# Computing the low-order weight residual on the Vector engine alone, and reducing the GpSimd program to row loads, mask adds, one memset and one router residual

A Trainium2 kernel in raw Bass, reviewed for correctness before it was run.

## The reference

~~~python
import jax, jax.numpy as jnp
from jax import lax
import numpy as np
D_MODEL = 1024
BATCH = 1
SEQ = 256
DEPTH = 2
GRID_W = 64
NA_HEADS = 8
NA_HEAD_DIM = 64
NA_WIDTH = NA_HEADS * NA_HEAD_DIM
NA_KH_MAX = 8
NA_KW = 16
FN_GROUPS = 8
FN_GROUP_DIM = 64
FN_WIDTH = FN_GROUPS * FN_GROUP_DIM
LRU_BLOCKS = 8
LRU_BLOCK_DIM = 64
LRU_WIDTH = LRU_BLOCKS * LRU_BLOCK_DIM
LRU_C = 8.0
CONV_W = 4
CONV_PAD_LEFT = 2
N_BRANCH = 3
BRANCH_WIDTH = 512
SPLITS = [NA_WIDTH, 2 * NA_WIDTH, 3 * NA_WIDTH, 3 * NA_WIDTH + FN_WIDTH,
          3 * NA_WIDTH + FN_WIDTH + LRU_WIDTH, 3 * NA_WIDTH + FN_WIDTH + 2 * LRU_WIDTH]
IN_COLS = 3 * NA_WIDTH + FN_WIDTH + 2 * LRU_WIDTH + N_BRANCH * D_MODEL
D_FF = 3 * D_MODEL
N_EXPERTS = 8
TOP_K = 2
D_FF_EXPERT = D_FF // TOP_K
N_DENSE = (DEPTH + 1) // 2
N_MOE = DEPTH // 2
RMS_EPS = 1e-6
kernel_name = 'hybrid_na_fnet_rglru_moe_encoder'
def rms_norm(x, g):
    xf = x.astype(jnp.float32)
    y = xf * lax.rsqrt(jnp.mean(xf * xf, axis=-1, keepdims=True) + RMS_EPS)
    return (y * g.astype(jnp.float32)).astype(x.dtype)
def neighbourhood_attention(q, k, v, rpb, rows):
    b, s, _ = q.shape
    kh = min(NA_KH_MAX, rows)
    def to_grid(t):
        return t.reshape(b, rows, GRID_W, NA_HEADS, NA_HEAD_DIM).transpose(0, 3, 1, 2, 4)
    qg, kg, vg = to_grid(q), to_grid(k), to_grid(v)
    cols = np.arange(GRID_W)
    col_start = np.clip(cols - NA_KW // 2, 0, GRID_W - NA_KW)
    col_idx = col_start[:, None] + np.arange(NA_KW)[None, :]
    col_off = col_idx - cols[:, None] + (NA_KW - 1)
    rpb_c = rpb.astype(jnp.float32)[:, :, col_off]
    scale = NA_HEAD_DIM ** -0.5
    def one_row(r):
        rs = jnp.clip(r - kh // 2, 0, rows - kh)
        k_band = lax.dynamic_slice_in_dim(kg, rs, kh, axis=2)
        v_band = lax.dynamic_slice_in_dim(vg, rs, kh, axis=2)
        q_row = lax.dynamic_index_in_dim(qg, r, axis=2, keepdims=False)
        k_win = k_band[:, :, :, col_idx, :]
        v_win = v_band[:, :, :, col_idx, :]
        row_off = rs + jnp.arange(kh) - r + (NA_KH_MAX - 1)
        bias = jnp.take(rpb_c, row_off, axis=1).transpose(0, 2, 1, 3)
        scores = jnp.einsum('bhcd,bhicjd->bhcij', q_row, k_win,
                            preferred_element_type=jnp.float32) * scale + bias[None]
        p = jax.nn.softmax(scores.reshape(b, NA_HEADS, GRID_W, kh * NA_KW), axis=-1)
        p = p.reshape(scores.shape).astype(v.dtype)
        return jnp.einsum('bhcij,bhicjd->bhcd', p, v_win)
    out = lax.map(one_row, jnp.arange(rows))
    return out.transpose(1, 0, 3, 2, 4).reshape(b, s, NA_WIDTH)
def fourier_mix(u):
    b, s, _ = u.shape
    ug = u.astype(jnp.float32).reshape(b, s, FN_GROUPS, FN_GROUP_DIM)
    f = jnp.fft.fft2(ug, axes=(1, 3), norm='ortho').real
    return f.reshape(b, s, FN_WIDTH).astype(u.dtype)
def centred_depthwise_conv(u, w, bias):
    s = u.shape[1]
    up = jnp.pad(u, ((0, 0), (CONV_PAD_LEFT, CONV_W - 1 - CONV_PAD_LEFT), (0, 0)))
    y = up[:, 0:s] * w[0]
    for t in range(1, CONV_W):
        y = y + up[:, t:t + s] * w[t]
    return y + bias
def block_diag(u, w, bias):
    b, s, _ = u.shape
    ub = u.reshape(b, s, LRU_BLOCKS, LRU_BLOCK_DIM)
    return jnp.einsum('bsnc,ncd->bsnd', ub, w).reshape(b, s, LRU_WIDTH) + bias
def rg_lru_direction(u, wa, ba, wx, bx, lam, reverse):
    s = u.shape[1]
    uf = u.astype(jnp.float32)
    r = jax.nn.sigmoid(block_diag(u, wa, ba).astype(jnp.float32))
    i = jax.nn.sigmoid(block_diag(u, wx, bx).astype(jnp.float32))
    log_a = -LRU_C * r * jax.nn.softplus(-lam.astype(jnp.float32))
    a = jnp.exp(log_a)
    mult = jnp.sqrt(-jnp.expm1(2.0 * log_a))
    first = s - 1 if reverse else 0
    mult = jnp.where((jnp.arange(s) == first)[None, :, None], jnp.ones_like(mult), mult)
    bterm = mult * i * uf
    def combine(c1, c2):
        a1, b1 = c1
        a2, b2 = c2
        return a1 * a2, a2 * b1 + b2
    _, h = lax.associative_scan(combine, (a, bterm), axis=1, reverse=reverse)
    return h
def recurrent_branch(u_x, u_gate, conv_w, conv_b, wa, ba, wx, bx, lam):
    c = centred_depthwise_conv(u_x, conv_w, conv_b)
    h = (rg_lru_direction(c, wa[0], ba[0], wx[0], bx[0], lam[0], False)
         + rg_lru_direction(c, wa[1], ba[1], wx[1], bx[1], lam[1], True))
    return (h * jax.nn.gelu(u_gate.astype(jnp.float32))).astype(u_x.dtype)
def hybrid_mixer(xn, rows, w_in, b_in, rpb, conv_w, conv_b, wa, ba, wx, bx, lam, w_branch, w_out):
    b, s, d = xn.shape
    proj = xn @ w_in + b_in
    q, k, v, u_f, u_x, u_g, gates = jnp.split(proj, SPLITS, axis=-1)
    y_a = neighbourhood_attention(q, k, v, rpb, rows)
    y_b = fourier_mix(u_f)
    y_c = recurrent_branch(u_x, u_g, conv_w, conv_b, wa, ba, wx, bx, lam)
    br = jnp.stack([y_a, y_b, y_c], axis=2)
    y_br = jnp.einsum('bskc,kcd->bskd', br, w_branch)
    g = jax.nn.sigmoid(gates.astype(jnp.float32)).reshape(b, s, N_BRANCH, d)
    merged = jnp.sum(g * y_br.astype(jnp.float32), axis=2).astype(xn.dtype)
    return merged @ w_out
def swiglu(x, w_gu, w_down):
    g, u = jnp.split(x @ w_gu, 2, axis=-1)
    return (jax.nn.silu(g) * u) @ w_down
def moe_swiglu(x, w_router, w_gu, w_down):
    b, s, d = x.shape
    xt = x.reshape(b * s, d)
    logits = (xt @ w_router).astype(jnp.float32)
    top_v, top_i = lax.top_k(logits, TOP_K)
    top_w = jax.nn.softmax(top_v, axis=-1)
    comb = jnp.sum(jax.nn.one_hot(top_i, N_EXPERTS, dtype=jnp.float32) * top_w[..., None], axis=1)
    y = jnp.zeros((b * s, d), jnp.float32)
    for e in range(N_EXPERTS):
        y = y + comb[:, e:e + 1] * swiglu(xt, w_gu[e], w_down[e]).astype(jnp.float32)
    return y.astype(x.dtype).reshape(b, s, d)
def setup_inputs(seed: int = 0) -> dict:
    key = jax.random.key(seed)
    ks = jax.random.split(key, 24)
    f32 = jnp.float32
    def nrm(kk, shape, scale):
        return jax.random.normal(kk, shape, f32) * scale
    a_c = jax.random.uniform(ks[11], (DEPTH, 2, LRU_WIDTH), f32, 0.9, 0.999)
    a_base = a_c ** (1.0 / LRU_C)
    lru_lambda = jnp.log(a_base) - jnp.log1p(-a_base)
    return {
        'x': nrm(ks[0], (BATCH, SEQ, D_MODEL), 1.0),
        'norm_mix_g': 1.0 + nrm(ks[1], (DEPTH, D_MODEL), 0.02),
        'w_in': nrm(ks[2], (DEPTH, D_MODEL, IN_COLS), D_MODEL ** -0.5),
        'b_in': nrm(ks[3], (DEPTH, IN_COLS), 0.02),
        'na_rpb': nrm(ks[4], (DEPTH, NA_HEADS, 2 * NA_KH_MAX - 1, 2 * NA_KW - 1), 0.02),
        'conv_w': nrm(ks[5], (DEPTH, CONV_W, LRU_WIDTH), CONV_W ** -0.5),
        'conv_b': nrm(ks[6], (DEPTH, LRU_WIDTH), 0.02),
        'lru_wa': nrm(ks[7], (DEPTH, 2, LRU_BLOCKS, LRU_BLOCK_DIM, LRU_BLOCK_DIM), LRU_BLOCK_DIM ** -0.5),
        'lru_ba': nrm(ks[8], (DEPTH, 2, LRU_WIDTH), 0.02),
        'lru_wx': nrm(ks[9], (DEPTH, 2, LRU_BLOCKS, LRU_BLOCK_DIM, LRU_BLOCK_DIM), LRU_BLOCK_DIM ** -0.5),
        'lru_bx': nrm(ks[10], (DEPTH, 2, LRU_WIDTH), 0.02),
        'lru_lambda': lru_lambda,
        'w_branch': nrm(ks[12], (DEPTH, N_BRANCH, BRANCH_WIDTH, D_MODEL), BRANCH_WIDTH ** -0.5),
        'w_out': nrm(ks[13], (DEPTH, D_MODEL, D_MODEL), D_MODEL ** -0.5),
        'norm_ffn_g': 1.0 + nrm(ks[14], (DEPTH, D_MODEL), 0.02),
        'ffn_w_gu': nrm(ks[15], (N_DENSE, D_MODEL, 2 * D_FF), D_MODEL ** -0.5),
        'ffn_w_down': nrm(ks[16], (N_DENSE, D_FF, D_MODEL), D_FF ** -0.5),
        'router_w': nrm(ks[17], (N_MOE, D_MODEL, N_EXPERTS), D_MODEL ** -0.5),
        'moe_w_gu': nrm(ks[18], (N_MOE, N_EXPERTS, D_MODEL, 2 * D_FF_EXPERT), D_MODEL ** -0.5),
        'moe_w_down': nrm(ks[19], (N_MOE, N_EXPERTS, D_FF_EXPERT, D_MODEL), D_FF_EXPERT ** -0.5),
        'final_g': 1.0 + nrm(ks[20], (D_MODEL,), 0.02),
    }
def reference(x, norm_mix_g, w_in, b_in, na_rpb, conv_w, conv_b, lru_wa, lru_ba, lru_wx, lru_bx,
              lru_lambda, w_branch, w_out, norm_ffn_g, ffn_w_gu, ffn_w_down, router_w, moe_w_gu,
              moe_w_down, final_g):
    rows = x.shape[1] // GRID_W
    h = x
    for l in range(DEPTH):
        xn = rms_norm(h, norm_mix_g[l])
        h = h + hybrid_mixer(xn, rows, w_in[l], b_in[l], na_rpb[l], conv_w[l], conv_b[l],
                             lru_wa[l], lru_ba[l], lru_wx[l], lru_bx[l], lru_lambda[l],
                             w_branch[l], w_out[l])
        xn = rms_norm(h, norm_ffn_g[l])
        if l % 2 == 0:
            h = h + swiglu(xn, ffn_w_gu[l // 2], ffn_w_down[l // 2])
        else:
            h = h + moe_swiglu(xn, router_w[l // 2], moe_w_gu[l // 2], moe_w_down[l // 2])
    return rms_norm(h, final_g)
_drawn_inputs = setup_inputs
def setup_inputs(seed=0):
    import zlib
    import numpy as np
    out = dict(_drawn_inputs(seed))
    spreads = {}
    factors = {'na_rpb': 14.599, 'lru_ba': 26.001, 'lru_bx': 7.631, 'final_g': 8.692}
    for name, (base, spread) in spreads.items():
        noise = np.random.default_rng([zlib.crc32(name.encode()), seed]).standard_normal(out[name].shape)
        drawn = base * np.exp(spread * noise) if base else spread * noise
        out[name] = __import__('jax').numpy.asarray(drawn.astype(out[name].dtype))
    for name, factor in factors.items():
        out[name] = (out[name] * factor).astype(out[name].dtype)
    return out
~~~

## The kernel before

This version passed the check below.

Parts that the change does not touch are left out, as marked.

~~~python
import math
from contextlib import ExitStack
import numpy as np
import concourse.bass as bass
from concourse import mybir
F32 = mybir.dt.float32
F32R = mybir.dt.float32r
U32 = mybir.dt.uint32
I32 = mybir.dt.int32
ALU = mybir.AluOpType
ACT = mybir.ActivationFunctionType
AX_X = mybir.AxisListType.X
GELU_C = math.sqrt(2 / math.pi)
P = 128
SEQ, D = 256, 1024
TT = SEQ // P
KC = D // P
GRID_W = 64
ROWS = SEQ // GRID_W
HEADS, HD = 8, 64
KH_MAX, KW = 8, 16
BR = 512
BC = BR // P
IN_COLS = 3 * BR + BR + 2 * BR + 3 * D
D_FF = 3 * D
E, FE = 8, D_FF // 2
SCALE = HD ** -0.5
EPS = 1e-6
NEG = -1e30
BT_SLOTS = ROWS + 2
UNIT = 1024
RAW = 6
RAW_MOE = 18
RH = 4
CUT, CUT_MOE = 512, 704
AHEAD = RH - 1
UF, UX, Q, K, V, UG = 3, 4, 0, 1, 2, 5
GROUPS = [UF, UX, Q, K, V, UG] + list(range(6, 12))
GATE0 = 6
U_IN = 4 * len(GROUPS)
BRANCHES = [(dg, k) for dg in range(2) for k in (1, 2, 0)]
U_BR = 2 * len(BRANCHES)
U_OUT = KC
U_MIX = U_IN + U_BR + U_OUT
FF_STEPS = D_FF // 512
U_FF = 12 * FF_STEPS
FE_STEPS = FE // 512
U_EX = 12 * FE_STEPS
BASE_MIX = [0, U_MIX + U_FF]
BASE_FF = U_MIX
BASE_MOE = 2 * U_MIX + U_FF
AT_F1, AT_F2, AT_LF, AT_LB, AT_GELU, AT_ATT = 8, 12, 16, 25, 34, 28
AT_CONV = 9
AT_MASK = (14, 16, 18, 20)
UNITS_ATT = [(hp, t) for hp in range(HEADS // 2) for t in range(TT)]
NA = len(UNITS_ATT)
C_ID, C_TRI, C_ONE, C_IOTA, C_CC, C_MASK, C_DFT, C_I8 = 0, 128, 256, 384, 640, 896, 960, 1472
C_COLS = 1480
FIRST_SLOTS = 128
def constants():
    c = np.zeros((P, C_COLS), np.float32)
    i = np.arange(P)
    c[:, C_ID:C_ID + P] = np.eye(P)
    c[:, C_TRI:C_TRI + P] = i[:, None] < i[None, :]
    c[:, C_ONE:C_ONE + P] = 1.0
    c[:, C_IOTA:C_IOTA + P] = np.where(i < FIRST_SLOTS, i, -1)
    c[:, C_IOTA + P:C_IOTA + 2 * P] = FIRST_SLOTS + i
    ang = 2 * np.pi * ((i[:, None] * i[None, :]) % HD) / HD
    same = (i[:, None] // HD) == (i[None, :] // HD)
# ... lines 70 to 84 left out
def build(nc, x, norm_mix_g, w_in, b_in, rpb, conv_w, conv_b, lru_wa, lru_ba, lru_wx, lru_bx,
          lru_lambda, w_branch, w_out, norm_ffn_g, ffn_w_gu, ffn_w_down, router_w, moe_w_gu,
          moe_w_down, final_g, consts, out):
    with ExitStack() as ctx:
        def sb(name, shape, dt=F32):
            return ctx.enter_context(nc.sbuf_tensor(name, shape, dt))
        def sem(name):
            return ctx.enter_context(nc.semaphore(name))
# ... lines 93 to 109 left out
        W = BC * SEQ
        N_BIAS, N_UX = HEADS * BT_SLOTS * GRID_W, BC * (SEQ + 4)
# ... lines 112 to 132 left out
        ps = ctx.enter_context(nc.psum_tensor("ps", [P, 8, 512], F32))
# ... lines 134 to 138 left out
        NB = IN_COLS // P
        O_CW = 2 * NB
        O_CB = O_CW + 2 * 4 * BC
        O_BA = O_CB + 2 * BC
        O_BX = O_BA + 4 * BC
        O_LAM = O_BX + 4 * BC
        N_COL = O_LAM + 4 * BC
        O_SP, O_NSP, O_HBA, O_HBX, O_BQ, O_GB = 0, 16, 32, 48, 64, 72
# ... lines 147 to 157 left out
        wtop = small[:, 152:168].rearrange("p (t e) -> p t e", t=TT)
        cnt = small[:, 168:176]
        cmax = small[:, 176:177]
        slot_w = small[:, 177:178]
        idxf = small[:, 180:184].rearrange("p (t e) -> p t e", t=TT)
        xg_h = xh[:, 0:4, :].rearrange("p c s -> p (c s)")
        xg_l = xl[:, 0:4, :].rearrange("p c s -> p (c s)")
        ys_h = xh[:, 4:8, :].rearrange("p c s -> p (c s)")
        ys_l = xl[:, 4:8, :].rearrange("p c s -> p (c s)")
        yhf = yh[:, :, :].rearrange("p c s -> p (c s)")
        ylf = yl[:, :, :].rearrange("p c s -> p (c s)")
        xhf = xh[:, :, :].rearrange("p c s -> p (c s)")
        xlf = xl[:, :, :].rearrange("p c s -> p (c s)")
        raw_full = [sem(f"raw_full{i}") for i in range(RAW)]
        mix_full = [sem(f"mix_full{i}") for i in range(RAW_MOE - RAW)]
        hi_done, lo_dve, lo_pool, unit_used = sem("hi_done"), sem("lo_dve"), sem("lo_pool"), sem("unit_used")
        ident_in, const_in, vec_in, rw_in = sem("ident_in"), sem("const_in"), sem("vec_in"), sem("rw_in")
        x_in = [sem(f"x_in{t}") for t in range(TT)]
        bias_in, wlru_in, row_in = sem("bias_in"), sem("wlru_in"), sem("row_in")
        vec_t, col_ok, lam_act, col2_ok, zeroed = sem("vec_t"), sem("col_ok"), sem("lam_act"), sem("col2_ok"), sem("zeroed")
        eps_ok, bias_ok = sem("eps_ok"), sem("bias_ok")
        h_ready, squares, rms_ok, normed = sem("h_ready"), sem("squares"), sem("rms_ok"), sem("normed")
        xt_ps, xh_ok, xl_ok, acc_first = sem("xt_ps"), sem("xh_ok"), sem("xl_ok"), sem("acc_first")
        evac_a, evac_d = sem("evac_a"), sem("evac_d")
        f1_ps, ut_a, ut_d, f2_ps, yb_full, yb_h, yb_l = sem("f1_ps"), sem("ut_a"), sem("ut_d"), sem("f2_ps"), sem("yb_full"), sem("yb_h"), sem("yb_l")
        conv_ok, lru_ps, lru_tanh, lru_dec, mult_in, mult_ok, scanned = (
            sem("conv_ok"), sem("lru_ps"), sem("lru_tanh"), sem("lru_dec"), sem("mult_in"), sem("mult_ok"), sem("scanned"))
        gelu_in, gelu_t, yc_ok, yc_h, yc_l = sem("gelu_in"), sem("gelu_t"), sem("yc_ok"), sem("yc_h"), sem("yc_l")
        s_ps, s_max, p_exp, p_norm, pt_ps, pt_ok, av_ps, ya_h, ya_l = (
            sem("s_ps"), sem("s_max"), sem("p_exp"), sem("p_norm"), sem("pt_ps"), sem("pt_ok"), sem("av_ps"), sem("ya_h"), sem("ya_l"))
        merged, mh_ok, ml_ok = sem("merged"), sem("mh_ok"), sem("ml_ok")
# ... lines 189 to 197 left out
        ACT_EVACS = [g not in (UF, V) for g in GROUPS] + [False] * len(BRANCHES)
        DVE_EVACS = [g < GATE0 for g in GROUPS] + [True] * len(BRANCHES)
        def group_end(l, n):
            return BASE_MIX[l] + (4 * (n + 1) if n < len(GROUPS) else U_IN + 2 * (n + 1 - len(GROUPS)))
        def evacs(which, l, n):
            return l * sum(which) + sum(which[:n + 1])
        def ff_count(p, e, s):
            return 2 * FF_STEPS + E * FE_STEPS * p + FE_STEPS * e + s + 1
        def at_count(p, s):
            return E * FE_STEPS * p + s + 1
        def place(u):
            if u < BASE_MOE:
                return raw[:, u % RAW, :], raw_full[u % RAW], 16 * (u // RAW + 1)
            turn, j = (u - BASE_MOE) // RAW_MOE, (u - BASE_MOE) % RAW_MOE
            if j < RAW:
                return raw[:, (BASE_MOE + j) % RAW, :], raw_full[(BASE_MOE + j) % RAW], 16 * ((BASE_MOE + j) // RAW + turn + 1)
            return mix[:, UNIT * (j - RAW):UNIT * (j - RAW + 1)], mix_full[j - RAW], 16 * (turn + 1)
        block = ctx.enter_context(nc.Block())
        @block.sync
        def _(sp):
            def load(base, k, src, i=0, per=0):
                u = base + k
                ring = RAW_MOE if u >= BASE_MOE else RAW
                dst, arrived, _ = place(u)
                if u >= ring:
                    sp.wait_ge(lo_dve, i * per + (u - ring + 1))
                    sp.wait_ge(lo_pool, i * per + (u - ring + 1))
                sp.dma_start(dst.rearrange("p (k n) -> p k n", k=src.shape[1]), src).then_inc(arrived, 16)
            def square(w, r, c):
                return w[256 * r:256 * r + 256, 512 * c:512 * c + 512].rearrange("(k p) n -> p k n", p=P)
            def wide(w, r):
                return w[P * r:P * r + P, :].rearrange("(k p) n -> p k n", p=P)
            def load_tables(l, k):
                if 0 <= k < 4:
                    g, hh = k // 2, k % 2
                    w = (lru_wa, lru_wx)[g]
                    for d in range(2):
                        sp.dma_start(wlru[hh * HD:(hh + 1) * HD, d, g, :, :],
                                     w[l, d, hh::2, :, :].rearrange("m c o -> c m o")).then_inc(wlru_in, 16)
                elif 4 <= k < 4 + HEADS:
                    hd = k - 4
                    for r in range(2):
# ... lines 240 to 243 left out
            def load_vectors():
                sp.dma_start(rows_in[0:2 * NB, 0, :], b_in.rearrange("l (j p) -> (l j) p", p=P)).then_inc(vec_in, 16)
                r = 0
                for src, n in ((conv_w.rearrange("l t (m p) -> (l t m) p", p=P), O_CB - O_CW),
# ... lines 248 to 250 left out
                               (lru_lambda.rearrange("l d (m p) -> (l d m) p", p=P), 4 * BC)):
                    sp.dma_start(rows_in[r:r + n, 1, :], src).then_inc(vec_in, 16)
                    r += n
                sp.dma_start(cst[:, P:], consts[:, P:]).then_inc(const_in, 16)
                sp.dma_start(rw[:, :, :], router_w[0].rearrange("(c p) e -> p c e", p=P)).then_inc(rw_in, 16)
            def mixer(l):
                if l:
                    sp.wait_ge(s_max, NA * l)
                    sp.wait_ge(lru_ps, 2 * l)
                k = 0
                for g in GROUPS:
# ... lines 262 to 271 left out
                for r in range(U_OUT):
                    load(BASE_MIX[l], k, wide(w_out[l], r))
                    k += 1
            def dense():
                gu, down = ffn_w_gu[0], ffn_w_down[0]
                for r in range(4):
                    load(BASE_FF, r, square(gu, r, 0))
                for r in range(4):
                    load(BASE_FF, 4 + r, square(gu, r, FF_STEPS))
                with sp.Fori(0, FF_STEPS - 1) as i:
                    for half in range(2):
                        for r in range(4):
                            c = (i + (1 + half * FF_STEPS)) * 512
                            src = gu[256 * r:256 * r + 256, bass.ds(c, 512)].rearrange("(k p) n -> p k n", p=P)
                            load(BASE_FF + 8, 4 * half + r, src, i, 12)
                    for r in range(4):
                        src = down[bass.ds(i * 512 + r * P, P), :].rearrange("(k p) n -> p k n", p=P)
                        load(BASE_FF + 8, 8 + r, src, i, 12)
                for r in range(4):
                    load(BASE_FF, U_FF - 4 + r, wide(down, 4 * (FF_STEPS - 1) + r))
            def experts(p):
                base = BASE_MOE + p * E * U_EX
                if p == 0:
                    sp.wait_ge(lo_dve, BASE_MOE)
                    sp.wait_ge(lo_pool, BASE_MOE)
                with sp.Fori(0, E) as e:
                    k = 0
                    gu, dn = moe_w_gu[0, e], moe_w_down[0, e]
                    for what, s in (("gu", 0), ("gu", 1), ("dn", 0), ("gu", 2), ("dn", 1), ("dn", 2)):
                        if what == "gu":
                            for c in (s, FE_STEPS + s):
                                for r in range(4):
                                    load(base, k, square(gu, r, c), e, U_EX)
                                    k += 1
                        else:
                            for r in range(4):
                                load(base, k, wide(dn, 4 * s + r), e, U_EX)
                                k += 1
            sp.dma_start(h[:, 0, :], x[0, 0:P, :]).then_inc(x_in[0], 16)
            sp.dma_start(cst[:, 0:P], consts[:, 0:P]).then_inc(ident_in, 16)
            sp.dma_start(h[:, 1, :], x[0, P:2 * P, :]).then_inc(x_in[1], 16)
            mixer(0)
            dense()
            mixer(1)
            experts(0)
            sp.wait_ge(cnt_ok, 1)
            most = sp.value_load(cnt_i[0:1, 0:1], min_val=0, max_val=SEQ)
            with sp.If(most > FIRST_SLOTS):
                experts(1)
            for t in range(TT):
                sp.wait_ge(out_ok, t + 1)
                sp.dma_start(out[0, t * P:(t + 1) * P, :], hn[:, t, :]).then_inc(stored, 16)
            sp.wait_ge(stored, 16 * TT)
        @block.gpsimd
        def _(pool):
            def lo(base, k, i=0, per=0):
                u = base + k
                cut = CUT_MOE if base >= BASE_MOE else CUT
                pool.wait_ge(hi_done, i * per + (u + 1))
                pool.tensor_tensor(w_lo[:, u % RH, cut:], place(u)[0][:, cut:],
                                   w_hi[:, u % RH, cut:].bitcast(F32), ALU.subtract).then_inc(lo_pool, 1)
            def load_row(src, offset, read=None, count=0):
                if read is not None:
                    pool.wait_ge(read, count)
                pool.dma_start(row[:, :], bass.AP(src.tensor, offset, [[0, P], [1, D]])).then_inc(row_in, 16)
            def mask_tables(l, hp):
                pool.wait_ge(const_in, 16)
                pool.wait_ge(bias_in, 16 * 2 * (HEADS * l + 2 * hp + 2))
                n = 2 * BT_SLOTS
                m = cst[:, C_MASK:C_MASK + GRID_W].unsqueeze(1).to_broadcast([P, n, GRID_W])
                pool.tensor_tensor(bias_t[:, n * hp:n * hp + n, :], bias_t[:, n * hp:n * hp + n, :], m,
                                   ALU.add).then_inc(bias_ok, 1)
            def mixer(l):
                for k in range(U_MIX):
                    if k == 3:
                        load_row(b_in, l * IN_COLS + 2 * BR, normed, 2 * TT * (2 * l + 1))
                    if k in AT_MASK:
                        mask_tables(l, AT_MASK.index(k))
                    if k == 28:
                        load_row(norm_ffn_g, l * D, evac_d, evacs(DVE_EVACS, l, GROUPS.index(V)))
                    lo(BASE_MIX[l], k)
            def dense():
                for k in range(8):
                    lo(BASE_FF, k)
                load_row(norm_mix_g, D, normed, 2 * TT * 2)
                with pool.Fori(0, FF_STEPS - 1) as i:
                    for k in range(12):
                        lo(BASE_FF + 8, k, i, 12)
                for k in range(4):
                    lo(BASE_FF + U_FF - 4, k)
            def experts(p):
                with pool.Fori(0, E) as e:
                    for k in range(U_EX):
                        lo(BASE_MOE + p * E * U_EX, k, e, U_EX)
            load_row(norm_mix_g, 0)
            pool.memset(ux_t[:, :, :], 0.0).then_inc(zeroed, 1)
            mixer(0)
            dense()
            mixer(1)
            load_row(final_g, 0, normed, 2 * TT * 4)
            pool.wait_ge(hnh_ok, 1)
            pool.tensor_tensor(ylf[:, 0:D], gflat[:, 0:D], yhf[:, 0:D].bitcast(F32),
                               ALU.subtract).then_inc(hnl_pool, 1)
            experts(0)
            pool.wait_ge(cnt_ok, 1)
            most = pool.value_load(cnt_i[0:1, 0:1], min_val=0, max_val=SEQ)
            with pool.If(most > FIRST_SLOTS):
                experts(1)
        @block.scalar
        def _(act):
            links = [0]
            def link(ins):
                links[0] += 1
                ins.then_inc(act_link, 1)
                act.wait_ge(act_link, links[0])
            def hi(base, k, i=0, per=0):
                u = base + k
                ring = RAW_MOE if u >= BASE_MOE else RAW
                src, arrived, count = place(u)
                act.wait_ge(arrived, 16 * (per // ring) * i + count)
                if u >= RH:
                    act.wait_ge(unit_used, i * per + (u - RH + 1))
                act.activation(w_hi[:, u % RH, :], src, ACT.Copy).then_inc(hi_done, 1)
            def norm(n):
                if n == 0:
# ... lines 397 to 411 left out
            def mixer(l):
                B = BASE_MIX[l]
# ... lines 414 to 424 left out
                for k in range(U_MIX):
# ... lines 426 to 435 left out
                    if k <= U_IN and k % 4 == 0 and n >= 0 and ACT_EVACS[n]:
                        g = GROUPS[n]
                        act.wait_ge(unit_used, group_end(l, n))
                        b0 = 2 * (n % 2)
                        bc = l * NB + 4 * g
# ... lines 441 to 517 left out
                    if j >= 4 and j % 2 == 0 and j - 3 < NA:
                        hp = (j - 3) // 2
                        act.wait_ge(av_ps, NA * l + j - 2)
                        act.activation(yh[:, hp, :], ps[:, 6, 0:SEQ], ACT.Copy).then_inc(ya_h, 1)
                    for dg in range(2):
                        if k == U_IN + 6 * (dg + 1) + 1:
                            for b in range(2):
                                act.wait_ge(merged, 4 * l + 2 * dg + b + 1)
                                at = 1024 * dg + 512 * b
                                act.activation(xhf[:, at:at + 512], gflat[:, at:at + 512],
                                               ACT.Copy, scale=0.5).then_inc(mh_ok, 1)
            def step_hi(n, dst, i=0, per=0):
                for b in range(2):
                    act.wait_ge(prod_ok, 2 * i * per + (2 * n - 1 + b))
                    act.activation(dst[:, 512 * b:512 * b + 512], prod_t[:, 512 * b:512 * b + 512],
                                   ACT.Copy).then_inc(ah_ok, 1)
            def dense():
                B = BASE_FF
# ... lines 536 to 539 left out
                def silu(n, g_end, i=0):
                    act.wait_ge(unit_used, i * 12 + g_end)
                    if n > 1:
                        act.wait_ge(prod_ok, 2 * i + 2 * (n - 1))
# ... lines 544 to 548 left out
                with act.Fori(0, FF_STEPS - 1) as i:
                    for k in range(12):
                        hi(B + 8, k, i, 12)
                        if k == 2:
                            act.wait_ge(unit_used, i * 12 + (B + 8))
                            step_hi(1, yhf[:, 0:1024], i, 1)
                        if k == 7:
# ... lines 556 to 560 left out
            def experts(p):
                B = BASE_MOE + p * E * U_EX
                def silu(e, s):
                    act.wait_ge(unit_used, e * U_EX + (B + (4, 12, 24)[s]))
                    act.wait_ge(prod_ok, e * FE_STEPS + (ff_count(p, 0, s) - 1))
                    act.activation(silu_t[:, 0:512], ps[:, 2 * (s % 2), :], ACT.Silu).then_inc(silu_ok, 1)
# ... lines 567 to 573 left out
                def rows_hi(n, e):
                    act.wait_ge(unit_used, e * U_EX + (B + (E * U_EX if n % (E + 1) == 0 else 0)))
                    for b in range(2):
                        ins = act.activation(ys_h[:, 512 * b:512 * b + 512], ps[:, 4 + b, :], ACT.Copy,
# ... lines 578 to 583 left out
                if p == 0:
                    for t in range(TT):
                        act.wait_ge(normed, 2 * (TT * 3 + t + 1))
                        act.activation(yhf[:, D * t:D * t + D], gflat[:, D * t:D * t + D], ACT.Copy).then_inc(hnh_ok, 1)
                        if t == 0:
# ... lines 589 to 639 left out
            experts(0)
            act.wait_ge(cnt_ok, 1)
            most = act.value_load(cnt_i[0:1, 0:1], min_val=0, max_val=SEQ)
            with act.If(most > FIRST_SLOTS):
                experts(1)
            norm(4)
        @block.vector
        def _(dve):
            links = [0]
            most = []
            def link(ins):
                links[0] += 1
                ins.then_inc(dve_link, 1)
                dve.wait_ge(dve_link, links[0])
            def lo(base, k, i=0, per=0):
                u = base + k
                cut = CUT_MOE if base >= BASE_MOE else CUT
                dve.wait_ge(hi_done, i * per + (u + 1))
                dve.tensor_tensor(w_lo[:, u % RH, 0:cut], place(u)[0][:, 0:cut],
                                  w_hi[:, u % RH, 0:cut].bitcast(F32), ALU.subtract).then_inc(lo_dve, 1)
            def norm(n):
                for t in range(TT):
                    dve.wait_ge(rms_ok, TT * n + t + 1)
                    link(dve.reciprocal(rinv[:, t:t + 1], rms[:, t:t + 1]))
                    if t == 0:
                        dve.wait_ge(row_in, 16 * ({0: 0, 1: 2, 2: 3, 3: 5, 4: 6}[n] + 1))
                    for half in range(2):
                        q = slice(512 * half, 512 * half + 512)
                        ins = dve.scalar_tensor_tensor(out=hn[:, t, q], in0=h[:, t, q], scalar=rinv[:, t:t + 1],
                                                       in1=row[:, q], op0=ALU.mult, op1=ALU.mult)
                        if n < 4:
                            ins.then_inc(normed, 1)
                    if n == 4:
                        ins.then_inc(out_ok, 1)
            def norm_lo(n):
                for b in range(4):
                    dve.wait_ge(xh_ok, 4 * n + b + 1)
                    dve.tensor_tensor(xlf[:, 512 * b:512 * b + 512], ps[:, 4 + b, :],
                                      xhf[:, 512 * b:512 * b + 512].bitcast(F32), ALU.subtract).then_inc(xl_ok, 1)
            def add_acc(n, end):
                for t in range(TT):
                    if t == 0:
                        dve.wait_ge(acc_first, n)
                    else:
                        dve.wait_ge(unit_used, end)
                    for half in range(2):
                        ins = dve.tensor_tensor(h[:, t, 512 * half:512 * half + 512], ps[:, 4 + 2 * t + half, :],
# ... lines 687 to 716 left out
            def mixer(l):
                B = BASE_MIX[l]
# ... lines 719 to 725 left out
                for k in range(U_MIX):
# ... lines 727 to 733 left out
                    if k <= U_IN and k % 4 == 0 and n >= 0 and DVE_EVACS[n]:
                        g = GROUPS[n]
                        dve.wait_ge(unit_used, group_end(l, n))
                        b0 = 2 * (n % 2)
                        bc = l * NB + 4 * g
                        if g in (UF, V):
                            dve.wait_ge(row_in, 16 * (3 * l + 2))
                            for t in range(TT):
                                dst = uf_t[:, BR * t:BR * t + BR] if g == UF else v_t[:, t, :]
                                off = BR if g == UF else 0
                                i = dve.tensor_tensor(dst, ps[:, b0 + t, :], row[:, off:off + BR], ALU.add)
                            i.then_inc(evac_d, 1)
                        else:
                            for m in range(2, 4):
# ... lines 748 to 751 left out
                                else:
# ... lines 753 to 756 left out
                                    i = dve.tensor_scalar(dst, src, col[:, bc + m:bc + m + 1], None, ALU.add)
                            i.then_inc(evac_d, 1)
                    if AT_CONV <= k < AT_CONV + 4:
                        tap = k - AT_CONV
                        if tap == 0:
                            dve.wait_ge(evac_a, evacs(ACT_EVACS, l, 1))
                            dve.wait_ge(evac_d, evacs(DVE_EVACS, l, 1))
                            if l:
                                dve.wait_ge(lru_ps, 2 * l)
# ... lines 766 to 798 left out
                    if k == AT_F2 + 2:
                        dve.wait_ge(yb_h, l + 1)
                        dve.tensor_tensor(ylf[:, D:2 * D], lru[:, 2, :], yhf[:, D:2 * D].bitcast(F32),
                                          ALU.subtract).then_inc(yb_l, 1)
                    j = (k - AT_ATT) // 2 if (k - AT_ATT) % 2 == 0 else -1
                    if 0 <= j < NA:
                        hp, t = UNITS_ATT[j]
                        dve.wait_ge(s_ps, NA * l + j + 1)
                        dve.wait_ge(bias_ok, 4 * l + hp + 1)
                        if j >= 2:
                            dve.wait_ge(pt_ps, NA * l + j - 1)
# ... lines 810 to 825 left out
                    if j >= 4 and j % 2 == 0 and j - 3 < NA:
                        hp = (j - 3) // 2
                        dve.wait_ge(ya_h, 4 * l + hp + 1)
                        dve.tensor_tensor(yl[:, hp, :], ps[:, 6, 0:SEQ], yh[:, hp, :].bitcast(F32),
                                          ALU.subtract).then_inc(ya_l, 1)
                    for d, at in ((0, AT_LF), (1, AT_LB)):
                        t_buf = uf_t[:, :] if d else lru[:, 2, :]
# ... lines 833 to 922 left out
            def step_lo(n, i=0, per=0, at=0):
                for b in range(2):
                    dst = slice(at + 512 * b, at + 512 * b + 512)
                    dve.wait_ge(ah_ok, 2 * i * per + (2 * n - 1 + b))
                    dve.tensor_tensor(ylf[:, dst], prod_t[:, 512 * b:512 * b + 512], yhf[:, dst].bitcast(F32),
                                      ALU.subtract).then_inc(al_ok, 1)
            def dense():
                B = BASE_FF
# ... lines 931 to 955 left out
            def experts(p):
                B = BASE_MOE + p * E * U_EX
                def product_rows(s, e):
                    dve.wait_ge(unit_used, e * U_EX + (B + (8, 16, 28)[s]))
                    dve.wait_ge(silu_ok, e * FE_STEPS + ff_count(p, 0, s))
                    dve.wait_ge(prod_ok, e * FE_STEPS + (ff_count(p, 0, s) - 1))
# ... lines 962 to 965 left out
                def product_lo(s, e):
                    dve.wait_ge(ah_ok, e * FE_STEPS + ff_count(p, 0, s))
                    o = 2048 + 512 * (s % 2)
                    dve.tensor_tensor(ylf[:, o:o + 512], ps[:, 2 * (s % 2), :], yhf[:, o:o + 512].bitcast(F32),
                                      ALU.subtract).then_inc(al_ok, 1)
                def gather_rows(n, e):
                    dve.wait_ge(gr_ps, e * 2 + (2 * n + 2))
                    dve.tensor_copy(xrow[:, 512:1024], ps[:, 7, :]).then_inc(xr_d, 1)
                def gather_lo(n, e):
                    for b in range(2):
                        dve.wait_ge(xgh_ok, e * 2 + (2 * n + b + 1))
                        dve.tensor_tensor(xg_l[:, 512 * b:512 * b + 512], ps[:, 6 + b, :],
                                          xg_h[:, 512 * b:512 * b + 512].bitcast(F32), ALU.subtract).then_inc(xgl_ok, 1)
                def rows_lo(n, e):
                    for b in range(2):
                        dve.wait_ge(ysh_ok, e * 2 + (2 * (n - 1) + b + 1))
                        dve.scalar_tensor_tensor(out=ys_l[:, 512 * b:512 * b + 512], in0=ps[:, 4 + b, :], scalar=slot_w,
                                                 in1=ys_h[:, 512 * b:512 * b + 512].bitcast(F32), op0=ALU.mult,
                                                 op1=ALU.subtract).then_inc(ysl_ok, 1)
                def scatter_add(n, e, qs=range(4)):
                    for q in qs:
# ... lines 987 to 990 left out
                if p == 0:
# ... lines 992 to 997 left out
                    dve.tensor_tensor(ylf[:, D:2 * D], gflat[:, D:2 * D], yhf[:, D:2 * D].bitcast(F32),
                                      ALU.subtract).then_inc(hnl_dve, 1)
                    lo(B, 0)
                    route()
# ... lines 1002 to 1042 left out
            def route():
# ... lines 1044 to 1060 left out
                dve.tensor_tensor(mask[:, :, 0:E], oh1, oh2, ALU.add).then_inc(mask_ok, 1)
                dve.tensor_tensor(wtop[:, :, 1:2], top8[:, :, 1:2], top8[:, :, 0:1], ALU.subtract).then_inc(lg_d, 1)
                dve.wait_ge(pos_ps, 1)
                link(dve.tensor_copy(pos[:, :, 0:E], ps[:, 1, 64:64 + TT * E].rearrange("p (t e) -> p t e", t=TT)))
            def route_weights():
# ... lines 1066 to 1077 left out
                link(dve.tensor_reduce(cmax, ps[:, 3, 0:E], AX_X, ALU.max))
                dve.tensor_copy(cnt_i[:, 0:1], cmax).then_inc(cnt_ok, 1)
                dve.wait_ge(cnt_ok, 1)
            dve.memset(eps_t[:, :], EPS).then_inc(eps_ok, 1)
            mixer(0)
            dense()
            mixer(1)
            norm(3)
            experts(0)
            with dve.If(most[0] > FIRST_SLOTS):
                experts(1)
            dve.memset(cmax, 0.0).then_inc(h_ready, TT)
            norm(4)
        @block.tensor
        def _(pe):
            mm = pe.matmul
            def mm3(dst, ah, al, bh, bl, first, last):
                mm(dst, ah, bh, start=first, stop=False, skip_group_check=True)
                mm(dst, ah, bl, start=False, stop=False, skip_group_check=True)
                return mm(dst, al, bh, start=False, stop=last, skip_group_check=True)
            def split(base, k, i=0, per=0):
                u = base + k
                pe.wait_ge(lo_dve, i * per + (u + 1))
                pe.wait_ge(lo_pool, i * per + (u + 1))
                return w_hi[:, u % RH, :], w_lo[:, u % RH, :]
            def unit_columns(base, k, r, banks, xs, width, i=0, per=0, last=None):
                wh, wl = split(base, k, i, per)
                for kk in range(2):
                    for m in range(4):
                        at = width * m
                        dst = ps[:, banks + at // 512, at % 512:at % 512 + width]
                        c = 2 * r + kk
                        o = 512 * kk + P * m
                        ins = mm3(dst, wh[:, o:o + P], wl[:, o:o + P], xs[0][:, width * c:width * c + width],
                                  xs[1][:, width * c:width * c + width],
                                  first=(c == 0 and at % 512 == 0), last=(last == c))
                ins.then_inc(unit_used, 1)
                return ins
            def unit_tokens(base, k, r, banks, i=0, per=0):
                wh, wl = split(base, k, i, per)
                for kk in range(2):
                    for t in range(TT):
                        c = 2 * r + kk
                        ins = mm3(ps[:, banks + t, :], xh[:, c, P * t:P * t + P], xl[:, c, P * t:P * t + P],
                                  wh[:, 512 * kk:512 * kk + 512], wl[:, 512 * kk:512 * kk + 512],
                                  first=(c == 0), last=(c == KC - 1))
                ins.then_inc(unit_used, 1)
            def unit_wide(base, k, a_h, a_l, tiles, first, last, i=0, per=0):
                wh, wl = split(base, k, i, per)
                for t in range(tiles):
# ... lines 1128 to 1131 left out
                    if last and t < tiles - 1:
                        ins.then_inc(acc_first, 1)
                ins.then_inc(unit_used, 1)
            def keep_warm(n):
                for _ in range(n):
                    pe.transpose(ps[:, 2, 0:P], ident, ident)
            def norm(n):
                for t in range(TT):
                    if n == 0:
                        keep_warm((8, 6)[t])
                    for c in range(KC):
                        if c % (KC // 2) == 0:
                            pe.wait_ge(normed, 2 * (TT * n + t) + c // (KC // 2) + 1)
                        at = SEQ * (c % 2) + P * t
                        ins = pe.transpose(ps[:, 4 + c // 2, at:at + P], hn[:, t, P * c:P * c + P], ident)
                        if t == TT - 1 and c % 2:
                            ins.then_inc(xt_ps, 1)
            def mixer(l):
                B = BASE_MIX[l]
# ... lines 1151 to 1153 left out
                for k in range(U_MIX):
# ... lines 1155 to 1162 left out
                    if k == AT_F1:
                        pe.wait_ge(evac_d, evacs(DVE_EVACS, l, 0))
                        pe.wait_ge(xl_ok, 8 * l + 4)
                        for m in range(BC):
# ... lines 1167 to 1196 left out
                    if 0 <= j < NA:
                        hp, t = UNITS_ATT[j]
                        if j == 0:
                            pe.wait_ge(evac_a, evacs(ACT_EVACS, l, 3))
                            pe.wait_ge(evac_d, evacs(DVE_EVACS, l, 4))
                            pe.wait_ge(lru_tanh, 4 * (l + 1))
                        else:
# ... lines 1204 to 1209 left out
                    if 3 <= j < NA + 3:
                        hp, t = UNITS_ATT[j - 3]
                        pe.wait_ge(pt_ok, NA * l + j - 2)
                        if hp >= 1 and t == 0:
                            pe.wait_ge(ya_l, 4 * l + hp)
                        for kt in range(TT):
                            for hh in range(2):
# ... lines 1217 to 1230 left out
                    if k < U_IN:
                        n, r = k // 4, k % 4
                        if r == 0:
                            if n >= 2:
                                pe.wait_ge(evac_a, evacs(ACT_EVACS, l, n - 2))
                                pe.wait_ge(evac_d, evacs(DVE_EVACS, l, n - 2))
                            elif l and n == 0:
                                pe.wait_ge(prod_ok, 2 * FF_STEPS)
                        if n == 0:
                            pe.wait_ge(xl_ok, 8 * l + r + 1)
# ... lines 1241 to 1244 left out
                    elif k < U_IN + U_BR:
# ... lines 1246 to 1248 left out
                        if r == 0:
                            pe.wait_ge(evac_a, evacs(ACT_EVACS, l, n - 2))
                            pe.wait_ge(evac_d, evacs(DVE_EVACS, l, n - 2))
                            if dg == 0:
                                y_ok, count = ((ya_l, 4 * l + 4), (yb_l, l + 1), (yc_l, l + 1))[br]
# ... lines 1254 to 1261 left out
            def dense():
                B = BASE_FF
                norm(1)
                def gate_up(B, n, i=0, per=0):
                    for k in range(8):
                        if k < 4 and n == 1:
# ... lines 1268 to 1272 left out
                        unit_columns(B, k, k % 4, 2 * (k // 4), (xhf, xlf), SEQ, i, per, last=KC - 1)
                def down(B, n, first, last, i=0, per=0, c=0):
                    for k in range(4):
                        if k % 2 == 0:
# ... lines 1277 to 1330 left out
            def experts(p):
                B = BASE_MOE + p * E * U_EX
# ... lines 1333 to 1409 left out
_INS = ["x", "norm_mix_g", "w_in", "b_in", "na_rpb", "conv_w", "conv_b", "lru_wa", "lru_ba", "lru_wx", "lru_bx",
        "lru_lambda", "w_branch", "w_out", "norm_ffn_g", "ffn_w_gu", "ffn_w_down", "router_w", "moe_w_gu",
        "moe_w_down", "final_g"]
def kernel(**inputs):
# ... lines 1414 to 1422 left out
    for name, a in arrays.items():
        a = np.ascontiguousarray(a)
        feeds[f"in_{name}_dram"] = a
        args.append(nc.dram_tensor(f"in_{name}_dram", a.shape, mybir.dt.from_np(a.dtype), kind="ExternalInput").ap())
    args.append(nc.dram_tensor("out_0_dram", (1, SEQ, D), F32, kind="ExternalOutput").ap())
# ... lines 1428 to 1431 left out
~~~

## The change

Each weight unit is split into a rounded high part and a residual. Before, the residual subtract was cut by columns between the Vector engine and GpSimd, with one completion semaphore each. This version gives all 1024 columns to the Vector engine and replaces `lo_dve` and `lo_pool` with a single `lo_done`. The GpSimd stream becomes a straight sequence of `load_row`, `mask_tables`, the `ux_t` memset and the `ylf[:, 0:D]` residual, so it no longer follows the unit loop or the expert branch.

~~~diff
--- before.py
+++ after.py
@@ -31,9 +31,8 @@
 UNIT = 1024
 RAW = 6
 RAW_MOE = 18
 RH = 4
-CUT, CUT_MOE = 512, 704
 AHEAD = RH - 1
 UF, UX, Q, K, V, UG = 3, 4, 0, 1, 2, 5
 GROUPS = [UF, UX, Q, K, V, UG] + list(range(6, 12))
 GATE0 = 6
@@ -50,9 +49,8 @@
 BASE_FF = U_MIX
 BASE_MOE = 2 * U_MIX + U_FF
 AT_F1, AT_F2, AT_LF, AT_LB, AT_GELU, AT_ATT = 8, 12, 16, 25, 34, 28
 AT_CONV = 9
-AT_MASK = (14, 16, 18, 20)
 UNITS_ATT = [(hp, t) for hp in range(HEADS // 2) for t in range(TT)]
 NA = len(UNITS_ATT)
 C_ID, C_TRI, C_ONE, C_IOTA, C_CC, C_MASK, C_DFT, C_I8 = 0, 128, 256, 384, 640, 896, 960, 1472
 C_COLS = 1480
@@ -169,9 +167,9 @@
         xhf = xh[:, :, :].rearrange("p c s -> p (c s)")
         xlf = xl[:, :, :].rearrange("p c s -> p (c s)")
         raw_full = [sem(f"raw_full{i}") for i in range(RAW)]
         mix_full = [sem(f"mix_full{i}") for i in range(RAW_MOE - RAW)]
-        hi_done, lo_dve, lo_pool, unit_used = sem("hi_done"), sem("lo_dve"), sem("lo_pool"), sem("unit_used")
+        hi_done, lo_done, unit_used = sem("hi_done"), sem("lo_done"), sem("unit_used")
         ident_in, const_in, vec_in, rw_in = sem("ident_in"), sem("const_in"), sem("vec_in"), sem("rw_in")
         x_in = [sem(f"x_in{t}") for t in range(TT)]
         bias_in, wlru_in, row_in = sem("bias_in"), sem("wlru_in"), sem("row_in")
         vec_t, col_ok, lam_act, col2_ok, zeroed = sem("vec_t"), sem("col_ok"), sem("lam_act"), sem("col2_ok"), sem("zeroed")
@@ -219,10 +217,9 @@
                 u = base + k
                 ring = RAW_MOE if u >= BASE_MOE else RAW
                 dst, arrived, _ = place(u)
                 if u >= ring:
-                    sp.wait_ge(lo_dve, i * per + (u - ring + 1))
-                    sp.wait_ge(lo_pool, i * per + (u - ring + 1))
+                    sp.wait_ge(lo_done, i * per + (u - ring + 1))
                 sp.dma_start(dst.rearrange("p (k n) -> p k n", k=src.shape[1]), src).then_inc(arrived, 16)
             def square(w, r, c):
                 return w[256 * r:256 * r + 256, 512 * c:512 * c + 512].rearrange("(k p) n -> p k n", p=P)
             def wide(w, r):
@@ -291,10 +288,9 @@
                     load(BASE_FF, U_FF - 4 + r, wide(down, 4 * (FF_STEPS - 1) + r))
             def experts(p):
                 base = BASE_MOE + p * E * U_EX
                 if p == 0:
-                    sp.wait_ge(lo_dve, BASE_MOE)
-                    sp.wait_ge(lo_pool, BASE_MOE)
+                    sp.wait_ge(lo_done, BASE_MOE)
                 with sp.Fori(0, E) as e:
                     k = 0
                     gu, dn = moe_w_gu[0, e], moe_w_down[0, e]
                     for what, s in (("gu", 0), ("gu", 1), ("dn", 0), ("gu", 2), ("dn", 1), ("dn", 2)):
@@ -323,14 +319,8 @@
                 sp.dma_start(out[0, t * P:(t + 1) * P, :], hn[:, t, :]).then_inc(stored, 16)
             sp.wait_ge(stored, 16 * TT)
         @block.gpsimd
         def _(pool):
-            def lo(base, k, i=0, per=0):
-                u = base + k
-                cut = CUT_MOE if base >= BASE_MOE else CUT
-                pool.wait_ge(hi_done, i * per + (u + 1))
-                pool.tensor_tensor(w_lo[:, u % RH, cut:], place(u)[0][:, cut:],
-                                   w_hi[:, u % RH, cut:].bitcast(F32), ALU.subtract).then_inc(lo_pool, 1)
             def load_row(src, offset, read=None, count=0):
                 if read is not None:
                     pool.wait_ge(read, count)
                 pool.dma_start(row[:, :], bass.AP(src.tensor, offset, [[0, P], [1, D]])).then_inc(row_in, 16)
@@ -341,43 +331,21 @@
                 m = cst[:, C_MASK:C_MASK + GRID_W].unsqueeze(1).to_broadcast([P, n, GRID_W])
                 pool.tensor_tensor(bias_t[:, n * hp:n * hp + n, :], bias_t[:, n * hp:n * hp + n, :], m,
                                    ALU.add).then_inc(bias_ok, 1)
             def mixer(l):
-                for k in range(U_MIX):
-                    if k == 3:
-                        load_row(b_in, l * IN_COLS + 2 * BR, normed, 2 * TT * (2 * l + 1))
-                    if k in AT_MASK:
-                        mask_tables(l, AT_MASK.index(k))
-                    if k == 28:
-                        load_row(norm_ffn_g, l * D, evac_d, evacs(DVE_EVACS, l, GROUPS.index(V)))
-                    lo(BASE_MIX[l], k)
-            def dense():
-                for k in range(8):
-                    lo(BASE_FF, k)
-                load_row(norm_mix_g, D, normed, 2 * TT * 2)
-                with pool.Fori(0, FF_STEPS - 1) as i:
-                    for k in range(12):
-                        lo(BASE_FF + 8, k, i, 12)
-                for k in range(4):
-                    lo(BASE_FF + U_FF - 4, k)
-            def experts(p):
-                with pool.Fori(0, E) as e:
-                    for k in range(U_EX):
-                        lo(BASE_MOE + p * E * U_EX, k, e, U_EX)
+                load_row(b_in, l * IN_COLS + 2 * BR, normed, 2 * TT * (2 * l + 1))
+                for hp in range(HEADS // 2):
+                    mask_tables(l, hp)
+                load_row(norm_ffn_g, l * D, evac_d, evacs(DVE_EVACS, l, GROUPS.index(V)))
             load_row(norm_mix_g, 0)
             pool.memset(ux_t[:, :, :], 0.0).then_inc(zeroed, 1)
             mixer(0)
-            dense()
+            load_row(norm_mix_g, D, normed, 2 * TT * 2)
             mixer(1)
             load_row(final_g, 0, normed, 2 * TT * 4)
             pool.wait_ge(hnh_ok, 1)
             pool.tensor_tensor(ylf[:, 0:D], gflat[:, 0:D], yhf[:, 0:D].bitcast(F32),
                                ALU.subtract).then_inc(hnl_pool, 1)
-            experts(0)
-            pool.wait_ge(cnt_ok, 1)
-            most = pool.value_load(cnt_i[0:1, 0:1], min_val=0, max_val=SEQ)
-            with pool.If(most > FIRST_SLOTS):
-                experts(1)
         @block.scalar
         def _(act):
             links = [0]
             def link(ins):
@@ -652,12 +620,11 @@
                 ins.then_inc(dve_link, 1)
                 dve.wait_ge(dve_link, links[0])
             def lo(base, k, i=0, per=0):
                 u = base + k
-                cut = CUT_MOE if base >= BASE_MOE else CUT
                 dve.wait_ge(hi_done, i * per + (u + 1))
-                dve.tensor_tensor(w_lo[:, u % RH, 0:cut], place(u)[0][:, 0:cut],
-                                  w_hi[:, u % RH, 0:cut].bitcast(F32), ALU.subtract).then_inc(lo_dve, 1)
+                dve.tensor_tensor(w_lo[:, u % RH, :], place(u)[0],
+                                  w_hi[:, u % RH, :].bitcast(F32), ALU.subtract).then_inc(lo_done, 1)
             def norm(n):
                 for t in range(TT):
                     dve.wait_ge(rms_ok, TT * n + t + 1)
                     link(dve.reciprocal(rinv[:, t:t + 1], rms[:, t:t + 1]))
@@ -1096,10 +1063,9 @@
                 mm(dst, ah, bl, start=False, stop=False, skip_group_check=True)
                 return mm(dst, al, bh, start=False, stop=last, skip_group_check=True)
             def split(base, k, i=0, per=0):
                 u = base + k
-                pe.wait_ge(lo_dve, i * per + (u + 1))
-                pe.wait_ge(lo_pool, i * per + (u + 1))
+                pe.wait_ge(lo_done, i * per + (u + 1))
                 return w_hi[:, u % RH, :], w_lo[:, u % RH, :]
             def unit_columns(base, k, r, banks, xs, width, i=0, per=0, last=None):
                 wh, wl = split(base, k, i, per)
                 for kk in range(2):
~~~

## The check

The check is the build for the chip, then a run in the instruction-level simulator with its race detector on. The run must end, and the outputs must be finite and agree with the reference within bounds. The ways it can end:

A. it passes
B. a data race: two accesses to the same memory (SBUF, PSUM or DRAM) that nothing orders, a PSUM bank conflict among them
C. a semaphore race: a wait that different increments can meet, or an increment or clear that is not ordered with a wait and can change what the wait sees
D. deadlock or hang: instructions wait on each other for ever, whether the build finds the cycle, the simulator stops, or the run times out
E. NaN or inf turns up in an output or on the way
F. wrong values: finite, but they differ from the reference by more than the check allows
G. a read of memory that was never written or still holds another tile's data, or an access out of bounds
H. the build refuses the kernel: no space, an operand or instruction that the hardware rules do not allow, or a check of the builder such as low-precision accumulation
I. the chip stops the program with an error

## The review, before the run

**Weight ring (`raw`/`mix`, `w_hi`, `w_lo`).**
- The Vector engine writes all of `w_lo[:, u % RH, :]` after `dve.wait_ge(hi_done, i * per + (u + 1))`.
- ScalarE raised `hi_done` only after the unit arrived and after `act.wait_ge(unit_used, i * per + (u - RH + 1))`. That one wait therefore proves both that the raw data landed and that TensorE is done with unit u-4 of the slot.
- TensorE waits for `lo_done` u+1, which carries `hi_done` with it, so `w_hi` is ordered as well.
- Sync refills a raw slot after `lo_done` reaches u-ring+1. By then both readers of the old unit, ScalarE and the Vector engine, have finished.

**Counts.**
- `lo_done` rises once per unit, exactly as `lo_dve` did. The thresholds in `load`, `experts` and `split` keep their formulas.
- The loop strides still fit the rings: 12 divides by 6 and 4, and 36 divides by 18 and 4.
- The Vector program order does not move, and every `lo_dve` wait already existed. Removing the second semaphore only removes conditions, so it adds no cycle.

**Shapes.** `place(u)[0]`, `w_lo[:, u % RH, :]` and `w_hi[:, u % RH, :]` are all [128, 1024]. The subtract is the same fp32 operation.

**`row`.**
- There are seven loads in the same order as before. The waits are `normed` 4, `evac_d` 5, `normed` 8, `normed` 12, layer 1's V evacuation, then `normed` 16.
- Each wait names the last reader of the previous contents, and that reader had waited for that load's `row_in`. Only one load is outstanding at a time.
- The `norm_ffn_g` load may now start soon after the V evacuation instead of at k=28. The visible row readers in the mixer are UF and V, so it is safe.

**GpSimd stalls.** `mask_tables` needs bias DMAs that sync issues right after units 8 to 15, and sync needs `lo_done` up to 10 for that. The Vector engine's UF evacuation needs `row_in` 32, and that load is issued before the masks. Nothing waits in a circle. For layer 1 the bias DMAs follow `sp.wait_ge(s_max, NA * l)`, so the layer 0 readers are done.

**`mix` reuse for experts.** `sp.wait_ge(lo_done, BASE_MOE)` must also cover the GpSimd writes to `bias_t`. The mask adds reach the Vector engine through `bias_ok` before its later `lo` calls. The memset reaches the Vector engine through the UX evacuation and the convolution.

**Orderings formerly implied by `lo_pool`.**
- TensorE waiting on `lo_pool` also proved that the GpSimd memset, mask adds and router residual had finished. They now rest on `zeroed`, `bias_ok` and `hnl_pool` alone.
- The `bias_ok` wait is shown. The `zeroed` and `hnl_pool` waits sit in unshown lines. Both semaphores exist for this purpose, so the waits are probably present on every engine that needs them. If the Vector half of the UX evacuation lacks a `zeroed` wait, its write to `ux_t` races the memset.
- `ylf[:, 0:D]` itself is safe to write. `hnh_ok` follows `normed`, which follows the Vector engine's wait on TensorE's last mixer units.

**Least trusted place: `bias_in`.**
- The partial waits are 64, 128, 192 and 256 in layer 0, over 16 DMAs on one semaphore. At k=14 the old code had passed `hi_done` 14, so the first ten had at least been issued.
- Now GpSimd can stand at 64 while heads 2 and later are in flight. The Trainium skill's DMA page says completions on one issuing queue are not FIFO and advises one semaphore per in-flight slot, so on hardware a later head could fill the count.
- The old waits were already ambiguous in that sense, since issue is not completion, and that version passed. Heads 2 and later are also issued only after `lo_done` starts rising. The same checker most likely accepts the same waits here.

**Expert branch.** Dropping `value_load` and `If` on GpSimd is local, because each engine branches for itself and no remaining wait needs a second-pass GpSimd increment.

**Numerics.** Unchanged.

Chances: A 0.78, B 0.08, C 0.07, D 0.02, E 0.01, F 0.01, G 0.01, H 0.02, I 0.00.

Forecast: A

## The result

The version failed with a semaphore race.

~~~text
SemaphoreRace: Pool (I-1142) waits for semaphore $127 bias_in >= 64, which can be met by SP (I-83) (incremented it to 16), SP (I-84) (incremented it to 32), SP (I-87) (incremented it to 48), SP (I-88) (incremented it to 64) and also by SP (I-99) (incremented it to 144), SP (I-100) (incremented it to 160), SP (I-103) (incremented it to 176), SP (I-104) (incremented it to 192): on hardware the wait may pass after either.
~~~

## The repair

A later version passed the same check. Against the failing version:

~~~diff
--- before.py
+++ after.py
@@ -165,19 +165,20 @@
         yhf = yh[:, :, :].rearrange("p c s -> p (c s)")
         ylf = yl[:, :, :].rearrange("p c s -> p (c s)")
         xhf = xh[:, :, :].rearrange("p c s -> p (c s)")
         xlf = xl[:, :, :].rearrange("p c s -> p (c s)")
         raw_full = [sem(f"raw_full{i}") for i in range(RAW)]
         mix_full = [sem(f"mix_full{i}") for i in range(RAW_MOE - RAW)]
         hi_done, lo_done, unit_used = sem("hi_done"), sem("lo_done"), sem("unit_used")
         ident_in, const_in, vec_in, rw_in = sem("ident_in"), sem("const_in"), sem("vec_in"), sem("rw_in")
         x_in = [sem(f"x_in{t}") for t in range(TT)]
-        bias_in, wlru_in, row_in = sem("bias_in"), sem("wlru_in"), sem("row_in")
+        bias_in = [sem(f"bias_in{hp}") for hp in range(HEADS // 2)]
+        wlru_in, row_in = sem("wlru_in"), sem("row_in")
         vec_t, col_ok, lam_act, col2_ok, zeroed = sem("vec_t"), sem("col_ok"), sem("lam_act"), sem("col2_ok"), sem("zeroed")
         eps_ok, bias_ok = sem("eps_ok"), sem("bias_ok")
         h_ready, squares, rms_ok, normed = sem("h_ready"), sem("squares"), sem("rms_ok"), sem("normed")
         xt_ps, xh_ok, xl_ok, acc_first = sem("xt_ps"), sem("xh_ok"), sem("xl_ok"), sem("acc_first")
         evac_a, evac_d = sem("evac_a"), sem("evac_d")
         f1_ps, ut_a, ut_d, f2_ps, yb_full, yb_h, yb_l = sem("f1_ps"), sem("ut_a"), sem("ut_d"), sem("f2_ps"), sem("yb_full"), sem("yb_h"), sem("yb_l")
         conv_ok, lru_ps, lru_tanh, lru_dec, mult_in, mult_ok, scanned = (
             sem("conv_ok"), sem("lru_ps"), sem("lru_tanh"), sem("lru_dec"), sem("mult_in"), sem("mult_ok"), sem("scanned"))
         gelu_in, gelu_t, yc_ok, yc_h, yc_l = sem("gelu_in"), sem("gelu_t"), sem("yc_ok"), sem("yc_h"), sem("yc_l")
@@ -231,19 +232,19 @@
                     for d in range(2):
                         sp.dma_start(wlru[hh * HD:(hh + 1) * HD, d, g, :, :],
                                      w[l, d, hh::2, :, :].rearrange("m c o -> c m o")).then_inc(wlru_in, 16)
                 elif 4 <= k < 4 + HEADS:
                     hd = k - 4
                     for r in range(2):
                         src = bass.AP(rpb.tensor, ((l * HEADS + hd) * (2 * KH_MAX - 1) + KH_MAX - ROWS + 1 - r) * P,
                                       [[1, GRID_W], [P, BT_SLOTS], [1, GRID_W]])
                         sp.dma_start(bias_t[r * GRID_W:(r + 1) * GRID_W, hd * BT_SLOTS:(hd + 1) * BT_SLOTS, :],
-                                     src).then_inc(bias_in, 16)
+                                     src).then_inc(bias_in[hd // 2], 16)
             def load_vectors():
                 sp.dma_start(rows_in[0:2 * NB, 0, :], b_in.rearrange("l (j p) -> (l j) p", p=P)).then_inc(vec_in, 16)
                 r = 0
                 for src, n in ((conv_w.rearrange("l t (m p) -> (l t m) p", p=P), O_CB - O_CW),
                                (conv_b.rearrange("l (m p) -> (l m) p", p=P), 2 * BC),
                                (lru_ba.rearrange("l d (m p) -> (l d m) p", p=P), 4 * BC),
                                (lru_bx.rearrange("l d (m p) -> (l d m) p", p=P), 4 * BC),
                                (lru_lambda.rearrange("l d (m p) -> (l d m) p", p=P), 4 * BC)):
                     sp.dma_start(rows_in[r:r + n, 1, :], src).then_inc(vec_in, 16)
@@ -320,19 +321,19 @@
             sp.wait_ge(stored, 16 * TT)
         @block.gpsimd
         def _(pool):
             def load_row(src, offset, read=None, count=0):
                 if read is not None:
                     pool.wait_ge(read, count)
                 pool.dma_start(row[:, :], bass.AP(src.tensor, offset, [[0, P], [1, D]])).then_inc(row_in, 16)
             def mask_tables(l, hp):
                 pool.wait_ge(const_in, 16)
-                pool.wait_ge(bias_in, 16 * 2 * (HEADS * l + 2 * hp + 2))
+                pool.wait_ge(bias_in[hp], 16 * 4 * (l + 1))
                 n = 2 * BT_SLOTS
                 m = cst[:, C_MASK:C_MASK + GRID_W].unsqueeze(1).to_broadcast([P, n, GRID_W])
                 pool.tensor_tensor(bias_t[:, n * hp:n * hp + n, :], bias_t[:, n * hp:n * hp + n, :], m,
                                    ALU.add).then_inc(bias_ok, 1)
             def mixer(l):
                 load_row(b_in, l * IN_COLS + 2 * BR, normed, 2 * TT * (2 * l + 1))
                 for hp in range(HEADS // 2):
                     mask_tables(l, hp)
                 load_row(norm_ffn_g, l * D, evac_d, evacs(DVE_EVACS, l, GROUPS.index(V)))
~~~

## Why

**The wait.** `mask_tables` waits with `pool.wait_ge(bias_in, 16 * 2 * (HEADS * l + 2 * hp + 2))`. Only layer 0 with `hp` 0 gives 64, so that is the wait in the message. It is meant to say that heads 0 and 1 have landed, which is two halves each, four DMAs of 16.

**The increments.** Sync raises the same `bias_in` for all eight heads, two DMAs per head. That makes 16 DMAs and 256 per layer. DMAs 1 to 4, at 16 to 64, are heads 0 and 1. DMAs 9 to 12, at 144 to 192, are heads 4 and 5, which the message names as the other way to meet the wait. A count of 64 does not say whose increments it holds.

**What used to order them.** GpSimd ran `lo(BASE_MIX[l], k)` for every unit and reached the first mask at k = 14.
- By then it had passed `hi_done` 14, which ScalarE raises only after `act.wait_ge(arrived, ...)` for unit 13.
- Sync issues that unit after the table loads of heads 0 to 4. Each `load` past the ring waited on `lo_pool`.
- So at the first mask, GpSimd stood behind the full arrival of a later sync DMA over 128 partitions. By the Trainium skill's DMA page, such a copy uses all 16 engines, and each engine's increment lands only after that engine's earlier writes. On that reading the bias data of heads 0 and 1 was already in, and the partial count decided nothing.

**What the change did.** The new `mixer` runs `load_row(b_in, ...)`, whose wait in layer 0 is `normed` 4, and then goes directly to the four masks. Ahead of the first mask, no wait left on GpSimd follows the weight units, so it can stand at 64 with few bias DMAs issued. On the other side, the printed waits of sync's layer 0 loads are on `lo_done`, which the Vector engine raises. Nothing printed makes sync hold heads 2 to 7 until GpSimd has passed 64. The increments of later heads are then unordered with the wait.

**The repair.**
- `bias_in = [sem(f"bias_in{hp}") for hp in range(HEADS // 2)]` with `.then_inc(bias_in[hd // 2], 16)` gives each head pair its own count. One layer adds exactly four times 16, which is 64.
- `pool.wait_ge(bias_in[hp], 16 * 4 * (l + 1))` asks for all of it: 64, then 128. No other pair can contribute.
- Layer 1 cannot help meet the layer 0 wait. Sync starts layer 1's tables after `sp.wait_ge(s_max, NA * l)`, and the Vector engine's attention units wait on `bias_ok`, which follows the masks.

This is a cure: each wait now needs every increment of its own pair. Moving `wlru_in, row_in` to a separate line only restates those declarations. The single-engine residual stays and passes, so `lo_done` was not the fault.

**Not settled.** The tool's rule for accepting the earlier version is not shown; the account above is one that fits the printed code. Nor does the message explain why it lists heads 4 and 5 but not heads 2, 3, 6 and 7. Putting the masks back behind a wait on unit 15's `hi_done` might also pass; not run.

## On a chip

Yes, it can do harm: the Trainium skill's DMA page says that with DMAs in flight on one semaphore, early engine completions of a later DMA can fill the count, and it reports stale reads on trn2 from this. Here GpSimd could add the mask to table bytes not yet landed, and the late DMA could then overwrite them without the mask (this consequence is from the code, not run).

## The review in hindsight

The review named the cause, "Least trusted place: `bias_in`", and even the hardware mechanism, but gave C 0.07 and forecast A.

The step that went wrong is "The old waits were already ambiguous in that sense, since issue is not completion, and that version passed." It assumed that `hi_done` 14 proved only the issue of the bias DMAs. ScalarE's `hi` waits for `arrived` of unit 13 before it raises that count. Unit 13 is a full-width DMA issued on the same queue and, on the account above, after the tables of heads 0 to 4, so the old gate was close to proof of completion. The passing version was therefore no precedent for the new waits.

The second prop, "Heads 2 and later are also issued only after `lo_done` starts rising", orders those DMAs after the Vector engine and ScalarE. It says nothing about GpSimd passing 64. Asking what makes sync wait for GpSimd between head 1 and head 2 would have found no line among those printed.

The rest of the review's account of `lo_done`, the `row` loads and the expert branch stands with the repaired version's pass.

## What to carry to other kernels

When a loop of waits is removed from an engine, list every other wait in that engine's program and ask what the removed ones had already proved for it. A partial count on a semaphore shared by several DMAs in flight is in doubt unless the later DMAs cannot start before the wait passes, or another wait already proves that the awaited ones have landed. Otherwise give each group that is waited for separately its own semaphore and wait for its full total, and check that a later round on that semaphore cannot start before the wait passes. That an earlier version passed with the same wait is no evidence once the ordering around it has changed.
